# A change to a kernel

A Trainium2 kernel in raw Bass. Each change is traced through the code before it is run; then its result is given, and at the end why.

## The inputs

From the reference program:

~~~python
D_MODEL = 2048
BATCH = 1
SEQ = 512
DEPTH = 1
DEC_BATCH = 8
DEC_SEQ = 4
PAST_LEN = 4096
PAGE_SIZE = 128
D_MIX = D_MODEL
D_GLA = D_MIX // 2
GLA_HEADS = 4
GLA_DK = D_GLA // 2 // GLA_HEADS
GLA_DV = D_GLA // GLA_HEADS
GLA_RANK = 16
GLA_TAU = 16.0
GLA_CHUNK = 64
D_CONV = D_MIX // 4
CONV_W = 3
D_CM = D_MIX // 4
CM_HEADS = 4
CM_HD = D_CM // CM_HEADS
CM_CHUNK = 128
D_FF = ((8 * D_MODEL + 3 * 256 - 1) // (3 * 256)) * 256
EPS = 1e-6
IN_SIZES = (GLA_HEADS * GLA_DK, GLA_HEADS * GLA_DK, D_GLA, D_GLA, GLA_RANK,
            D_CONV, D_CONV, D_CONV, D_CM, D_CM)
D_IN = sum(IN_SIZES)
kernel_name = "hybrid_gla_shortconv_chunkmlp_step"
_drawn_inputs = setup_inputs
def setup_inputs(seed: int = 0) -> dict:
    key = jax.random.key(seed)
    ks = jax.random.split(key, 24)
    nrm = lambda k, s: jax.random.normal(k, s, dtype=jnp.float32)
    return {
        "x_prompt": nrm(ks[0], (BATCH, SEQ, D_MODEL)),
        "x_sample": nrm(ks[1], (DEC_BATCH, DEC_SEQ, D_MODEL)),
        "state_gla": nrm(ks[2], (DEPTH, DEC_BATCH, GLA_HEADS, GLA_DK, GLA_DV)),
        "state_conv": nrm(ks[3], (DEPTH, DEC_BATCH, CONV_W - 1, D_CONV)),
        "norm1_g": 1.0 + 0.05 * nrm(ks[4], (DEPTH, D_MODEL)),
        "w_in": nrm(ks[5], (DEPTH, D_MODEL, D_IN)) * D_MODEL ** -0.5,
        "w_a2": nrm(ks[6], (DEPTH, GLA_RANK, GLA_HEADS * GLA_DK)) * GLA_RANK ** -0.5,
        "b_a": 0.1 * nrm(ks[7], (DEPTH, GLA_HEADS * GLA_DK)),
        "gla_g": 1.0 + 0.05 * nrm(ks[8], (DEPTH, D_GLA)),
        "conv_w": nrm(ks[9], (DEPTH, CONV_W, D_CONV)) * CONV_W ** -0.5,
        "conv_b": 0.01 * nrm(ks[10], (DEPTH, D_CONV)),
        "cm_ln_g": 1.0 + 0.05 * nrm(ks[11], (DEPTH, D_CM)),
        "cm_ln_b": 0.01 * nrm(ks[12], (DEPTH, D_CM)),
        "cm_ws": 0.1 * nrm(ks[13], (DEPTH, CM_HEADS, CM_CHUNK, CM_CHUNK)),
        "cm_bs": 1.0 + 0.1 * nrm(ks[14], (DEPTH, CM_HEADS, CM_CHUNK)),
        "w_out": nrm(ks[15], (DEPTH, D_MIX, D_MODEL)) * D_MIX ** -0.5,
        "norm2_g": 1.0 + 0.05 * nrm(ks[16], (DEPTH, D_MODEL)),
        "w_gate": nrm(ks[17], (DEPTH, D_MODEL, D_FF)) * D_MODEL ** -0.5,
        "w_up": nrm(ks[18], (DEPTH, D_MODEL, D_FF)) * D_MODEL ** -0.5,
        "w_down": nrm(ks[19], (DEPTH, D_FF, D_MODEL)) * D_FF ** -0.5,
        "final_g": 1.0 + 0.05 * nrm(ks[20], (D_MODEL,)),
    }
def setup_inputs(seed=0):
    import zlib
    import numpy as np
    out = dict(_drawn_inputs(seed))
    spreads = {}
    factors = {'gla_g': 3.239, 'conv_b': 8.0, 'cm_ln_b': 5.759, 'cm_bs': 3.194, 'norm2_g': 2.826}
    for name, (base, spread) in spreads.items():
        noise = np.random.default_rng([zlib.crc32(name.encode()), seed]).standard_normal(out[name].shape)
        drawn = base * np.exp(spread * noise) if base else spread * noise
        out[name] = __import__('jax').numpy.asarray(drawn.astype(out[name].dtype))
    for name, factor in factors.items():
        out[name] = (out[name] * factor).astype(out[name].dtype)
    return out
~~~

## The kernel

This version passes the check below. Parts that the changes do not touch are left out, as marked.

~~~python
import math
from contextlib import ExitStack
import concourse.bass as bass
from concourse import mybir
F32 = mybir.dt.float32
F32R = mybir.dt.float32r
I32 = mybir.dt.int32
ALU = mybir.AluOpType
ACT = mybir.ActivationFunctionType
P = 128
D = 2048
KT = D // P
TP = 512
DB, DS = 8, 4
TS = DB * DS
T = TP + TS
QB = P + DS
TH = T // 2
HEADS, DK, DV, RANK = 4, 128, 256, 16
CHUNK = 64
KZ = 6 * RANK + 2
NCHUNK = TP // CHUNK
PAIRS = NCHUNK // 2
DFF = 5632
FT = DFF // P
EPS = 1e-6
T_Q, T_CV, T_CONV, T_CU, T_R, N_IN = 1, 17, 21, 33, 37, 39
HK = KT // 2
CH = HK * P
RING = 4
SHIFT = 4
BACKWARD = (2, 5)
RAW = 2
NP = 7
NR = 3
NQ = NR + 6
HQ = 6
Q_ORDER = (0, 1, 2, 3, 4, None, 5, 6)
NPQ = len(Q_ORDER)
C_Q = 10
C_T = C_Q + NPQ * NQ
C_OUT = C_T + 2 * (N_IN - T_CV)
MIX_SINGLE_AT = C_OUT - 6
HP = HK // 2
PAIRS_H = (3, 3, 4, 4, 4, 4)
PAIR_AT = tuple(sum(PAIRS_H[:c]) for c in range(len(PAIRS_H)))
NCH = len(PAIRS_H)
BATCHES = KT // 4
C_B = C_OUT + NP * BATCHES
C_ST = C_B + KT
NS = FT + NCH * BATCHES
HID_FORM = (0, 3, 6, 1, 4, 2, 5)
TAIL = NS - BATCHES
C11, C22, C12, C21 = range(4)
PARTS = ((0, 1), (1, 1), (0, 0), (1, 0))
HELD = TAIL - 1
HELD_ORDER = (0, 1, 2, 5, 4)
LAST_ORDER = HELD_ORDER + (3, 3, 6, 6)
T_OF = (0, 3, 1, 2)
T_LAST = HK - 1
MIX_ORDER = list(range(4, 12)) + list(range(12, KT)) + list(range(4))
HEAD_ORDER = (2, 3, 1, 0)
# ... lines 63 to 73 stand in the diff
ON_AT = tuple(C_T + i for i in (31, 32.5, 34, 35.5))
R_AT = C_T + 36
Z_BANK = (0, 1, 2, 3, 3)
WARM = 14
NV_OUT = 10
SPLIT_AT = {1: 2, 7: 3, 11: 4, 15: 5}
V_G1, V_G2, V_GF, V_GLA, V_CW, V_CB, V_LG, V_LB, NV = 0, 16, 32, 48, 56, 68, 72, 76, 80
A_KINDS = ("var1", "vt", "z", "b", "mu", "var_cm", "vvt", "p", "s", "on")
V_KINDS = A_KINDS + ("kdt", "zc", "qs")
def has_part(kinds, piece):
    return piece[0] in kinds and (kinds is V_KINDS or piece[0] != "s" or piece[1] == 1)
def mixer_plan():
    plan = {}
    for kind, places in (("var1", (VAR1_AT,)), ("z", Z_AT), ("b", B_AT), ("kdt", (KDT_AT,)), ("qs", QS_AT),
                         ("mu", (MU_AT,)), ("var_cm", (VAR_CM_AT,)), ("vvt", (VVT_AT,)), ("zc", ZC_AT), ("vt", VT_AT),
                         ("p", P_AT), ("s", S_AT), ("on", ON_AT)):
        for i, c in enumerate(places):
            plan.setdefault(c, []).append((kind, i))
    order = [piece for c in sorted(plan) for piece in plan[c]]
    return plan, order
def tile_of(c):
    return c // 2 if c < C_Q else T_CV + (c - C_T) // 2
class Count:
    def __init__(self):
        self.n = 0
    def up(self):
        self.n += 1
        return self.n
def build(nc, xT, w_alr, w_in, w_kv, w_kc, w_oa, w_out, w_gu, w_d4, w_d3, vecs, wa2, wm, wsbd, bs, s0, cbuf, ident, tri, maskA, maskS,
          bmask, yT, gla_p, gla_s, conv_o, cmv):
    with ExitStack() as ctx:
        def sb(name, shape, dt=F32):
            return ctx.enter_context(nc.sbuf_tensor(name, shape, dt))
        def sem(name):
            return ctx.enter_context(nc.semaphore(name))
        vec = sb("vec", [P, NV])
        idn = sb("idn", [P, P])
        onesf = sb("onesf", [P, P])
        rstd = sb("rstd", [P, T])
        tmp = sb("tmp", [P, 2, T])
        one = sb("one", [1, 1])
        cst = sb("cst", [P, 4, 2 + 2 * DB])
        w_raw = sb("w_raw", [P, RAW, CH])
        w_hi = sb("w_hi", [P, RING, CH + SHIFT], F32R)[:, :, 0:CH]
        w_lo = sb("w_lo", [P, RING, CH + SHIFT], F32R)[:, :, 0:CH]
        with nc.sbuf_tensor("y_first", [P, 4, HK, TH], F32) as y_first:
            pass
        op_hi = sb("op_hi", [P, KT, T], F32R)
        op_lo = sb("op_lo", [P, KT, T], F32R)
        with ExitStack() as late:
            late.enter_context(nc.sbuf_tensor("trunk_head", [P, 9, T], F32))
            hf_hi = late.enter_context(nc.sbuf_tensor("hf_hi", [P, NP, TH], F32R))
            hf_lo = late.enter_context(nc.sbuf_tensor("hf_lo", [P, NP, TH], F32R))
        trunk = sb("trunk", [P, KT, T])
        with nc.sbuf_tensor("y_second", [P, 4, HK, TH], F32) as y_second:
            pass
        with ExitStack() as late:
            sg_hi = late.enter_context(nc.sbuf_tensor("sg_hi", [P, 3, HK, TH], F32R))
            sg_lo = late.enter_context(nc.sbuf_tensor("sg_lo", [P, 3, HK, TH], F32R))
            hst = late.enter_context(nc.sbuf_tensor("hst", [P, 4, T], F32))
            w_22 = late.enter_context(nc.sbuf_tensor("w_22", [P, CH], F32))
            w_12 = late.enter_context(nc.sbuf_tensor("w_12", [P, CH], F32))
            w_s = late.enter_context(nc.sbuf_tensor("w_s", [P, CH], F32))
        with ExitStack() as late:
            th = late.enter_context(nc.sbuf_tensor("th", [P, 4, HQ, TH], F32R))
            tl = late.enter_context(nc.sbuf_tensor("tl", [P, 4, HQ, TH], F32R))
            alr_b = late.enter_context(nc.sbuf_tensor("alr_b", [P, T], F32))
            kv_22 = late.enter_context(nc.sbuf_tensor("kv_22", [P, HQ * P], F32))
            kv_12 = late.enter_context(nc.sbuf_tensor("kv_12", [P, HQ * P], F32))
            kv_s = late.enter_context(nc.sbuf_tensor("kv_s", [P, HQ * P], F32))
            kv_c = late.enter_context(nc.sbuf_tensor("kv_c", [P, CH], F32))
        with ExitStack() as states:
            s0_hi = states.enter_context(nc.sbuf_tensor("s0_hi", [P, 2, 4 * DV], F32R))
            s0_lo = states.enter_context(nc.sbuf_tensor("s0_lo", [P, 2, 4 * DV], F32R))
        with ExitStack() as late:
            late.enter_context(nc.sbuf_tensor("mix_head", [P, KT, T], F32))
            fa_hi = late.enter_context(nc.sbuf_tensor("fa_hi", [P, 3, HP, TH], F32R))
            fa_lo = late.enter_context(nc.sbuf_tensor("fa_lo", [P, 3, HP, TH], F32R))
        mix = sb("mix", [P, KT, T])
        kd = sb("kd", [P, 4, HEADS * DK])
# ... lines 154 to 254 left out
        post_v = sem("post_v")
# ... lines 256 to 350 left out
        def parts(kinds, piece):
            return sum(has_part(kinds, p) for p in order[:number(piece)])
# ... lines 353 to 411 left out
        def _(sp):
# ... lines 413 to 451 left out
            def store_s0(i):
                sp.wait_ge(post_v, parts(V_KINDS, ("s", i + 2)))
                sp.dma_start(s0_dram(gla_s, i), S0[:, i % 2, :]).then_inc(s0_out[i % 2], 16)
            def load_s0(i, again=0):
# ... lines 456 to 459 left out
                else:
                    sp.wait_ge(chunk_done, C_T)
# ... lines 462 to 496 left out
            for c in range(C_T, C_OUT):
                if c == C_T + 6:
                    sp.wait_ge(chunk_done, C_T)
                    sp.dma_start(wa2s, wa2).then_inc(wa_in, 16)
                if c == C_T + 14:
# ... lines 502 to 504 left out
                if c == C_T + 15:
# ... lines 506 to 513 left out
                if c == P_AT[-1] + 10:
                    sp.wait_ge(post_v, parts(V_KINDS, ("p", PAIRS - 1)))
# ... lines 516 to 526 left out
                if c == C_T:
                    sp.wait_ge(lo_ready, split_q(NPQ * (NQ - 1) + 4))
                    sp.dma_start(w_raw[:, 0, :], w_in[2 * 4]).then_inc(w_landed[0], 16)
                elif c == C_T + 1:
                    sp.wait_ge(s_kv_made, 4 * NQ - 1)
                    sp.dma_start(w_raw[:, 1, :], w_in[2 * 4 + 1]).then_inc(w_landed[1], 16)
                else:
                    load(c, w_in[c - C_T + 2 * 4], c)
# ... lines 535 to 673 left out
            nc.gpsimd.affine_select(out=wsb[:], in_=wsb[:], compare_op=ALU.is_ge, fill=0.0, base=0,
                                    pattern=[[0, 4], [1, TS]], channel_multiplier=-1).then_inc(zeroed, 1)
            for i, a in enumerate((1, 0)):
                pool.wait_ge(factor, i + 1)
                pool.wait_ge(y_scaled, KT + 4 * i)
                for k in range(NV_OUT, KT, 2):
                    y = trunk[:, k:k + 2, a * TH:(a + 1) * TH]
                    nc.gpsimd.tensor_tensor(y_out[a][k // HP][:, k % HP:k % HP + 2, :], y, rstd[:, a * TH:(a + 1) * TH].unsqueeze(1).to_broadcast([P, 2, TH]),
                                            ALU.mult).then_inc(out_p, 1)
        @block.scalar
        def _(act):
            own, took = Count(), Count()
            def chain(ins):
                ins.then_inc(a_own, 1)
                act.wait_ge(a_own, own.up())
            def load_tables(function):
                chain(nc.scalar.activation(one[:], one[:], function))
            def load_log():
                nc.scalar.preload_act_table_set("natural_log_exp_and_others")
            def take():
                act.wait_ge(v_to_a, took.up())
            def split_hi(c, slot):
                act.wait_ge(w_landed[slot % RAW], landed(c, slot))
                if not isinstance(c, int) or c >= 6:
                    act.wait_ge(chunk_done, c - 3)
                nc.scalar.copy(w_hi[:, slot % RING, :], w_raw[:, slot % RAW, :]).then_inc(hi_ready, 1)
            act.dma_start(vec[:], vecs).then_inc(consts_in, 16)
            act.dma_start(w_raw[:, 0, 0:CH // 2], w_in[0][:, 0:CH // 2]).then_inc(first_in, 16)
            act.wait_ge(zeroed, 1)
            load_tables(ACT.Sqrt)
            act.wait_ge(consts_in, 16)
            for k in range(KT):
                if k in (0, 2):
                    act.wait_ge(x_single[k // 2], 16)
                else:
                    act.wait_ge(x_in[k // 2], 16)
                nc.scalar.mul(op_hi[:, k, :], trunk[:, k, :], vec[:, V_G1 + k:V_G1 + k + 1]).then_inc(op_h, 1)
                if k == 0:
                    act.wait_ge(first_in, 16)
                    nc.scalar.copy(w_hi[:, 2, 0:CH // 2], w_raw[:, 0, 0:CH // 2]).then_inc(first_hi, 1)
                elif k == 1:
                    act.wait_ge(alr_w_in, 16)
                    act.wait_ge(zeroed, 3)
                    nc.scalar.copy(alw[:, :, 0:RANK], al_raw.rearrange("p (k m) -> p k m", k=KT)).then_inc(alr_hi, 1)
                    act.wait_ge(w_landed[0], landed(2, 2))
                    nc.scalar.copy(w_hi[:, 2, CH // 2:], w_raw[:, 0, CH // 2:]).then_inc(hi_ready, 1)
                elif k in SPLIT_AT:
                    split_hi(SPLIT_AT[k], SPLIT_AT[k])
            def early(out, src):
                nc.scalar.copy(two(out), src).then_inc(acc_free, 1)
            def t_hi_kv(i):
                at, end = GROUPS[i]
                act.wait_ge(kvt_made, 3 * (i + 1))
                nc.scalar.copy(th[:, :, at:end, :], xg[:, at:end, :, :].rearrange("p i b t -> p b i t")).then_inc(kvt_h, 1)
            act.wait_ge(alr_w, 1)
            for k in range(KT):
                if k >= 2:
                    act.wait_ge(sq_add, k - 1)
                nc.scalar.activation(tmp[:, k % 2, :], trunk[:, k, :], ACT.Square).then_inc(sq_done, 1)
                if k < 2 * HQ:
                    act.wait_ge(op_rdy, k + 1)
                    nc.scalar.mul(trunk[:, k, :], trunk[:, k, :], vec[:, V_G1 + k:V_G1 + k + 1]).then_inc(x_scaled, 1)
                if k == HK:
                    split_hi(6, 6)
                    act.wait_ge(chunk_done, 4)
                    early(alr, g23[0:2 * RANK, :, 0:TH])
                    early(q_first, accv(1))
                if k in (9, 12):
                    split_hi(4 + k // 3, 4 + k // 3)
                if k == 13:
                    act.wait_ge(chunk_done, 6)
                    act.wait_ge(kvt_rdy, 1)
                    early(qT[:, 1, :], accv(2))
                if k in (7, 11):
                    t_hi_kv(k // 4 - 1)
            def split_s0_hi(i):
                act.wait_ge(s0_in[i % 2], 16 * (i // 2 + 1))
                if i >= 2:
                    act.wait_ge(inter, number(("qs", i - 2)))
                if i == 0:
# ... lines 754 to 759 stand in the diff
                for e in range(2):
                    nc.scalar.activation(osq[:, e, :], mix[:, 2 * HEAD_ORDER[h] + e, :], ACT.Square).then_inc(osq_a, 1)
            def post(kind, i):
                if kind in ("z", "var_cm", "on"):
                    load_log()
                act.wait_ge(inter, number((kind, i)))
                last = None
                if kind == "var1":
                    last = nc.scalar.activation(two(rstd[:]), g01[:, :, 0:TH], ACT.Sqrt, bias=EPS, scale=1.0 / D)
                elif kind == "vt":
                    if i:
                        last = nc.scalar.copy(v[:, 4 * i - 2:4 * i, :, :], g23[:].rearrange("p a (j e) -> p a j e", j=4))
                elif kind == "z":
                    js = range(4) if i == 0 else (4,)
                    rows = P if i == 0 else TS
                    for j in js:
                        last = nc.scalar.activation(loga[0:rows, j, :], g[Z_BANK[j]][0:rows, :], ACT.Abs)
                    chain(last)
                    for j in js:
                        last = nc.scalar.activation(loga[0:rows, j, :], loga[0:rows, j, :], ACT.Exp, scale=-1.0)
                    chain(last)
                    for j in js:
                        last = nc.scalar.activation(loga[0:rows, j, :], loga[0:rows, j, :], ACT.Ln, bias=1.0)
                        if j < 3:
                            last.then_inc(a_to_v, 1)
                elif kind == "b":
                    w = 4 * (P if i < 4 else TS)
                    nc.scalar.activation(ex_p[:, 0:w], g[0][:, 0:w], ACT.Exp).then_inc(a_to_v, 1)
                    nc.scalar.activation(ex_n[:, 0:w], g[0][:, 0:w], ACT.Exp, scale=-1.0).then_inc(a_to_v, 1)
                    take()
                    last = nc.scalar.activation(ex_g[:, 0:w], ex_g[:, 0:w], ACT.Exp)
                elif kind == "mu":
                    for h in range(4):
                        take()
                        if h >= 2:
                            act.wait_ge(cm_add, h - 1)
                        last = nc.scalar.activation(cmq[:, h % 2, :], mix[:, 12 + h, :], ACT.Square)
                        if h < 3:
                            last.then_inc(cm_sq, 1)
                elif kind == "var_cm":
                    chain(nc.scalar.activation(two(lnb[:]), g23[:, :, 0:TH], ACT.Ln, bias=EPS, scale=1.0 / (4 * P)))
                    last = nc.scalar.activation(lnb[:], lnb[:], ACT.Exp, scale=-0.5)
                elif kind == "vvt":
                    act.wait_ge(post_v, parts(V_KINDS, ("var_cm", 0)))
                    act.dma_start(cmv, mix[:, 12:16, TP:T]).then_inc(cmv_out, 16)
                    nc.scalar.copy(vvt[:, 2, :], g[2])
                    last = nc.scalar.copy(vvt[:, 3, :], g[3])
                elif kind == "p":
                    last = nc.scalar.copy(mix[:, 0:8, P * i:P * (i + 1)],
                                          g01[:].rearrange("p a (s t) -> p (a s) t", s=4))
                elif kind == "s":
                    if i == 1:
                        nc.scalar.copy(vs4[0:TS, :], vs)
                        nc.scalar.copy(vs4[2 * TS:3 * TS, :], vs).then_inc(a_to_v, 1)
                        last = nc.scalar.copy(mix[:, 0:8, TP:T], g[0][:, 0:8 * TS].rearrange("p (s t) -> p s t", s=8))
                elif kind == "on":
                    chain(nc.scalar.activation(two(orstd), g01[:, :, 0:TH], ACT.Ln, bias=EPS, scale=1.0 / DV))
                    last = nc.scalar.activation(orstd, orstd, ACT.Exp, scale=-0.5)
                if last is None:
                    last = act.nop()
                last.then_inc(post_a, 1)
                if kind == "on" and i < 3:
                    out_squares(i + 1)
            def evac(t):
                if T_CV <= t < T_CONV:
                    take()
                    m = mix[:, 12 + t - T_CV, :]
                    nc.scalar.activation(m, m, ACT.Gelu).then_inc(gelu_done, 1)
                elif t >= T_CU:
                    gate_tile(t - T_CU, ACT.Gelu if t < T_R else ACT.Silu)
            def op_hi_tile(k):
                if k < KT - 2:
                    act.wait_ge(mix_done, k - 3)
                act.wait_ge(chunk_done, C_OUT)
                nc.scalar.copy(op_hi[:, k, :], mix[:, MIX_ORDER[k], :]).then_inc(op_h, 1)
            def mix_single_hi():
                act.wait_ge(mix_done, 4)
                act.wait_ge(front_done, 2 * NR)
                act.wait_ge(post_v, parts(V_KINDS, order[-1]))
                act.wait_ge(inter, number(order[-1]))
# ... lines 840 to 923 left out
            for i in range(4):
# ... lines 925 to 927 left out
                split_hi(C_T + i, C_T + i)
            for c in range(C_T, C_OUT):
# ... lines 930 to 947 left out
                if c == OSQ_AT:
                    act.wait_ge(post_v, parts(V_KINDS, ("p", PAIRS - 1)))
                    act.wait_ge(post_a, parts(A_KINDS, ("p", PAIRS - 1)))
                    out_squares(0)
                split_hi(c + 4, c + 4)
                if c == R_AT:
                    act.wait_ge(r_in, 16)
                    for i in range(2 * NR):
                        nc.scalar.activation(trunk[:, KT - 2 * NR + i, :], trunk[:, KT - 2 * NR + i, :], ACT.Silu)\
# ... lines 957 to 1028 left out
            def silu_gate(q):
                act.wait_ge(gate_in, q + 1)
                nc.scalar.activation(gate, gate, ACT.Silu).then_inc(gate_act, 1)
# ... lines 1032 to 1080 left out
            load_tables(ACT.Sqrt)
# ... lines 1082 to 1129 left out
            for s in range(1, NS - 1):
                for idx in range(NP if s != HELD else len(HELD_ORDER)):
# ... lines 1132 to 1138 left out
                    if s <= FT:
                        if idx == 0 and s >= 3 and s % 2:
                            hidden_t_hi(s - 2)
                        if s == 1 and idx == 1:
                            std()
                            load_tables(ACT.Silu)
# ... lines 1145 to 1194 left out
        def _(pe):
# ... lines 1196 to 1259 left out
            def piece(kind, i):
# ... lines 1261 to 1270 left out
                elif kind == "var_cm":
                    before = order[:number(("mu", 0))]
                elif (kind, i) == ("s", 0):
                    before = order[:number(("var_cm", 0))]
                if (kind, i) == ("zc", 0):
                    pe.wait_ge(post_v, parts(V_KINDS, ("vvt", 0)))
                elif any(p[0] in V_KINDS for p in before):
                    pe.wait_ge(post_v, sum(p[0] in V_KINDS for p in before))
# ... lines 1279 to 1301 left out
                elif kind == "mu":
                    pe.wait_ge(cm_sum, 3)
                    last = ones_product(g23, lnb[:])
                elif kind == "var_cm":
# ... lines 1306 to 1432 left out
            for c in range(C_T, C_OUT):
# ... lines 1434 to 1607 left out
        def _(dve):
# ... lines 1609 to 1722 left out
            def post(kind, i):
                dve.wait_ge(inter, number((kind, i)))
                last = None
                if kind == "var1":
                    dve.wait_ge(post_a, parts(A_KINDS, (kind, i)))
# ... lines 1728 to 1730 left out
                elif kind == "z":
                    for j in (range(4) if i == 0 else (4,)):
# ... lines 1733 to 1735 left out
                        else:
                            dve.wait_ge(post_a, parts(A_KINDS, (kind, i)))
# ... lines 1738 to 1740 left out
                elif kind == "b":
# ... lines 1742 to 1761 left out
                    dve.wait_ge(post_a, parts(A_KINDS, (kind, i)))
# ... lines 1763 to 1770 left out
                        nc.vector.tensor_tensor(heads(ex_g), kT[:, :, tok], heads(ex_g), ALU.mult)
                    last = nc.vector.tensor_tensor(kT[:, :, tok], kT[:, :, tok], heads(ex_n), ALU.mult)
                elif kind == "kdt":
                    chain(kd_out(4))
                    last = nc.vector.tensor_tensor(egp[:, ::2, :], egp[:, ::2, :], egp[:, 1::2, :], ALU.mult)
                elif kind == "mu":
                    for h in range(4):
                        nc.vector.scalar_tensor_tensor(out=two(mix[:, 12 + h, :]), in0=g23[:, :, 0:TH],
                                                       scalar=-1.0 / (4 * P), in1=two(mix[:, 12 + h, :]),
                                                       op0=ALU.mult, op1=ALU.add).then_inc(v_to_a, 1)
                    for h in range(4):
                        if h < 3:
                            dve.wait_ge(cm_sq, h + 1)
                        else:
                            dve.wait_ge(post_a, parts(A_KINDS, (kind, i)))
                        if h == 0:
                            last = nc.vector.tensor_copy(lnb[:], cmq[:, 0, :])
                        else:
                            dve.wait_ge(cm_add, h)
                            last = nc.vector.tensor_tensor(lnb[:], lnb[:], cmq[:, h % 2, :], ALU.add)
                        if h < 3:
                            last.then_inc(cm_add, 1)
                elif kind == "var_cm":
                    dve.wait_ge(post_a, parts(A_KINDS, (kind, i)))
                    for h in range(4):
                        last = nc.vector.scalar_tensor_tensor(out=mix[:, 12 + h, :], in0=mix[:, 12 + h, :],
                                                              scalar=vec[:, V_LG + h:V_LG + h + 1], in1=lnb[:],
                                                              op0=ALU.mult, op1=ALU.mult)
                    chain(last)
                    for h in range(4):
                        last = nc.vector.tensor_scalar(mix[:, 12 + h, :], mix[:, 12 + h, :],
                                                       vec[:, V_LB + h:V_LB + h + 1], None, ALU.add)
                elif kind == "vvt":
                    nc.vector.tensor_copy(vvt[:, 0, :], g[0])
                    last = nc.vector.tensor_copy(vvt[:, 1, :], g[1])
                elif kind == "zc":
                    if i == 0:
                        nc.vector.tensor_copy(vvts[:], g[0][0:TS, :])
                    hs = range(3) if i == 0 else (3,)
                    for h in hs:
                        last = nc.vector.tensor_tensor(
                            mix[:, 12 + h, 0:TP].rearrange("p (j t) -> p j t", j=4),
                            g[(h + 1) % 4].rearrange("p (j t) -> p j t", j=4),
                            bsb[:, h * P:(h + 1) * P].unsqueeze(1).to_broadcast([P, 4, P]), ALU.add)
                    if i == 1:
                        dve.wait_ge(cmv_out, 16)
                        for h in range(4):
                            last = nc.vector.tensor_tensor(
                                mix[:, 12 + h, TP:T].rearrange("p (b t) -> p b t", b=DB),
                                g[1][:, h * TS:(h + 1) * TS].rearrange("p (b t) -> p b t", b=DB),
                                bsb[:, h * P:h * P + DS].unsqueeze(1).to_broadcast([P, DB, DS]), ALU.add)
                elif kind == "vt":
                    if i == 1:
                        nc.vector.tensor_copy(alr_r[2 * RANK:4 * RANK, :], alr)
                        chain(nc.vector.tensor_copy(alr_r[0:2 * RANK, :], alr))
                        nc.vector.memset(f32(alr_r[6 * RANK:KZ, :]), -1.0)
                        nc.vector.tensor_tensor(alr_r[4 * RANK:6 * RANK, :], alr, f32(alr_r[0:2 * RANK, :]),
                                                ALU.subtract)
                    if i == 2:
                        dve.wait_ge(wa_in, 16)
                        dve.wait_ge(mid_in, 16 * 7)
                        chain(nc.vector.tensor_copy(wa2r, wa2s))
                        nc.vector.tensor_tensor(wa2r[2 * RANK:4 * RANK, :], wa2s[2 * RANK:4 * RANK, :],
                                                f32(wa2r[2 * RANK:4 * RANK, :]), ALU.subtract)
                        rows = slice(6 * RANK, KZ)
                        nc.vector.scalar_tensor_tensor(out=wa2r[rows, :], in0=f32(wa2r[rows, :]),
                                                       scalar=idn[rows, KZ - 1:KZ], in1=wa2s[rows, :],
                                                       op0=ALU.mult, op1=ALU.subtract)
                    if i == 0:
                        last = nc.vector.tensor_copy(vs.rearrange("t (a e) -> t a e", a=2), g01[0:TS])
                    else:
                        last = nc.vector.tensor_copy(v[:, 4 * i - 4:4 * i - 2, :, :],
                                                     g01[:].rearrange("p a (j e) -> p a j e", j=4))
                elif kind == "p":
                    for h in range(HEADS):
                        ds = g[2 + h // 2][:, (h % 2) * DV:(h % 2 + 1) * DV]
                        if i == 0:
                            last = nc.vector.tensor_copy(S[:, h, :], ds)
                        else:
                            last = nc.vector.scalar_tensor_tensor(out=S[:, h, :], in0=S[:, h, :],
# ... lines 1851 to 1856 stand in the diff
                        last = nc.vector.tensor_copy(o_tok.rearrange("t (a e) -> t a e", a=2), g01[0:2 * TS])
                elif kind == "s":
                    if i == 0:
                        for r in (0, TS):
                            nc.vector.tensor_copy(ovm[r:r + TS, :].rearrange("s (h t) -> s h t", h=HEADS),
                                                  idn[r:r + TS, r:r + TS].unsqueeze(1).to_broadcast([TS, HEADS, TS]))
                        chain(nc.vector.memset(ATs, 0.0))
                        last = nc.vector.copy_predicated(ATs, mS[2 * TS:], g[2][2 * TS:3 * TS, 0:HEADS * TS])
                    elif i == 1:
                        take()
                        for q in (1, 3):
                            nc.vector.tensor_tensor(vs4[q * TS:(q + 1) * TS, :], vs, f32(vs4[2 * TS:3 * TS, :]),
                                                    ALU.subtract)
                        last = mask_kd(0)
                    else:
                        n = i - 2
                        h, half = n // 2, n % 2
                        dve.wait_ge(s0_in[n % 2], 16 * (4 + n // 2 + 1))
                        if n + 1 < 8:
                            mask_kd(n + 1)
                        for b in range(4):
                            last = nc.vector.scalar_tensor_tensor(
                                out=S0[:, n % 2, b * DV:(b + 1) * DV], in0=S0[:, n % 2, b * DV:(b + 1) * DV],
                                scalar=egs[:, h, 4 * half + b:4 * half + b + 1],
                                in1=g[2 + b // 2][:, (b % 2) * DV:(b % 2 + 1) * DV], op0=ALU.mult, op1=ALU.add)
                elif kind == "on":
                    dve.wait_ge(post_a, parts(A_KINDS, (kind, i)))
                    if i < 3:
                        out_square_sum(i + 1)
                    for e in range(2):
                        m = 2 * HEAD_ORDER[i] + e
                        last = nc.vector.scalar_tensor_tensor(out=mix[:, m, :], in0=mix[:, m, :],
                                                              scalar=vec[:, V_GLA + m:V_GLA + m + 1], in1=orstd,
                                                              op0=ALU.mult, op1=ALU.mult)
                if last is None:
                    last = dve.nop()
                last.then_inc(post_v, 1)
            zpp = zp[:, 0:2 + TP]
            zps = zp[:, 2 + TP:].rearrange("p (b t) -> p b t", b=DB)
            def conv_tile(i):
                nc.vector.tensor_tensor(zpp[:, 2:], tmp[:, 0, 0:TP], tmp[:, 1, 0:TP], ALU.mult)
                nc.vector.tensor_tensor(zps[:, :, 2:], tmp[:, 0, TP:T].rearrange("p (b t) -> p b t", b=DB),
                                        tmp[:, 1, TP:T].rearrange("p (b t) -> p b t", b=DB), ALU.mult)
                chain(nc.vector.tensor_copy(zps[:, :, 0:2], cbs[:, i, :].rearrange("p (b t) -> p b t", b=DB)))
                mp = mix[:, 8 + i, 0:TP]
                ms = mix[:, 8 + i, TP:T].rearrange("p (b t) -> p b t", b=DB)
                for z, m, n in ((zpp, mp, TP), (zps, ms, DS)):
                    def tap(j):
                        return z[:, j:j + n] if n == TP else z[:, :, j:j + n]
                    for j in range(3):
                        w = vec[:, V_CW + 4 * j + i:V_CW + 4 * j + i + 1]
                        if j == 0:
                            chain(nc.vector.tensor_scalar(m, tap(0), w, vec[:, V_CB + i:V_CB + i + 1],
                                                          ALU.mult, ALU.add))
                        else:
                            chain(nc.vector.scalar_tensor_tensor(out=m, in0=tap(j), scalar=w, in1=m,
                                                                 op0=ALU.mult, op1=ALU.add))
                nc.vector.tensor_copy(cst[:, i, 0:2], zpp[:, TP:TP + 2])
                nc.vector.tensor_copy(cst[:, i, 2:].rearrange("p (b t) -> p b t", b=DB), zps[:, :, DS:DS + 2])
            def cm_total(j):
                dve.wait_ge(gelu_done, j)
                if j > 2:
                    dve.wait_ge(cm_sum, j - 2)
                nc.vector.tensor_tensor(lnb[:], mix[:, 12, :] if j == 2 else lnb[:], mix[:, 11 + j, :], ALU.add)\
                    .then_inc(cm_sum, 1)
            def gated(i):
                m = mix[:, 12 + i if i < 4 else i - 4, :]
                dve.wait_ge(silu_r, i + 1)
                nc.vector.tensor_tensor(m, m, tmp[:, i % 2, :], ALU.mult).then_inc(mix_done, 1)
            def evac(t):
                if t < T_CONV:
                    j = t - T_CV
                    normalised(two(mix[:, 12 + j, :]), acc[t % 2])
                    dve.wait_ge(acc_free, t + 1)
                    dve.nop().then_inc(v_to_a, 1)
                    if j >= 2:
                        cm_total(j)
                elif t < T_CU:
                    i, part = divmod(t - T_CONV, 3)
                    if part == 0 and i >= 1:
# ... lines 1937 to 1947 left out
                else:
                    i = t - T_CU
# ... lines 1950 to 2097 left out
            split_lo(C_T, C_T)
# ... lines 2099 to 2104 left out
            split_lo(C_T + 1, C_T + 1)
            kv_outputs(NQ - 1, C12)
            split_lo(C_T + 2, C_T + 2)
            kv_outputs(NQ - 1, C21)
            split_lo(C_T + 3, C_T + 3)
            nc.vector.tensor_tensor(qT[:, 0, :], q_first, rstd[:], ALU.mult)
            nc.vector.tensor_tensor(qT[:, 1:4, :], qT[:, 1:4, :], rstd[:].unsqueeze(1).to_broadcast([P, 3, T]), ALU.mult)
            for c in range(C_T, C_OUT):
                for kind, i in plan.get(c - 0.5, ()):
                    if kind in V_KINDS:
# ... lines 2115 to 2132 left out
                for kind, i in plan.get(c, ()):
                    if kind in V_KINDS:
# ... lines 2135 to 2138 left out
                if c == R_AT + 1:
                    dve.wait_ge(post_v, parts(V_KINDS, ("on", 2)))
# ... lines 2141 to 2525 left out
def kernel(**inputs):
# ... lines 2527 to 2537 left out
    parts, at = [], 0
    for n in (HEADS * DK, HEADS * DK, HEADS * DV, HEADS * DV, RANK, 512, 512, 512, 512, 512):
        parts.append(w[:, at:at + n])
        at += n
    wq, wk, wv, wr, wal, wcb, wcc, wch, wcu, wcv = parts
# ... lines 2543 to 2605 left out
~~~

## The check

Each version is built for the chip and then run in the instruction-level simulator with its race detector on. The run must end, and the outputs must be finite and agree with the reference within bounds. A version can fail by a data race, a semaphore race, a deadlock, NaN or inf, wrong values, a read of memory that it has not written, or a refusal by the build. The simulator fills memory that was never written with NaN and refuses most reads of bytes that still belong to an earlier tile.

## Change 1, to the kernel above

~~~diff
--- before.py
+++ after.py
@@ -63,11 +63,11 @@
 GROUPS = ((0, 2), (2, 4), (4, 6))
 VAR1_AT = 8
 VT_AT = tuple(C_T + i for i in range(3))
-Z_AT = (C_T + 3, C_T + 7)
-B_AT = tuple(C_T + i for i in (5, 6.5, 8, 9.5, 11))
-KDT_AT = C_T + 12.5
+Z_AT = (C_T + 3, C_T + 6)
+B_AT = tuple(C_T + i for i in (5, 7, 8.5, 10, 11.5))
+KDT_AT = C_T + 13
 QS_AT = tuple(C_T + 14 + i for i in range(8))
-MU_AT, VAR_CM_AT, VVT_AT, ZC_AT = C_T + 16.5, C_T + 18.5, C_T + 23, (C_T + 24, C_T + 25)
+MU_AT, VAR_CM_AT, VVT_AT, ZC_AT = C_T + 17.5, C_T + 19.5, C_T + 23, (C_T + 24, C_T + 25)
 S_AT = (C_T + 20, C_T + 22) + tuple(C_T + i for i in (26.5, 27.5, 28.5, 29.5, 30.5, 32, 33, 34.5))
 P_AT = tuple(C_T + 26 + i for i in range(4))
 OSQ_AT = C_T + 29
@@ -754,6 +754,8 @@
                     act.wait_ge(inter, number(("kdt", 0)))
                 nc.scalar.copy(s0_hi[:, i % 2, :], S0[:, i % 2, :]).then_inc(s0_split_h, 1)
             def gate_tile(i, function):
+                if i == T_R - T_CU:
+                    load_tables(ACT.Silu)
                 take()
                 nc.scalar.activation(tmp[:, i % 2, :], tmp[:, i % 2, :], function).then_inc(silu_r, 1)
             def out_squares(h):
@@ -1851,6 +1853,8 @@
                                                                   scalar=egp[:, 2 * i, h:h + 1], in1=ds,
                                                                   op0=ALU.mult, op1=ALU.add)
                 elif kind == "qs":
+                    if i == 4:
+                        dve.wait_ge(post_v, parts(V_KINDS, ("mu", 0)))
                     if i % 2 and i < 7:
                         last = query_blocks(i // 2 + 1)
                     if i == 7:
~~~

### Trace

1. Hunks.
 - Constants: second `z` moves from C_T+7 to +6. `b` goes from 5, 6.5, 8, 9.5, 11 to 5, 7, 8.5, 10, 11.5. `kdt` moves 12.5→13, `mu` 16.5→17.5, `var_cm` 18.5→19.5. These touch `order`, thus `inter`, `post_v`, `post_a`, `v_to_a`, `a_to_v`, banks `g`, and `loga`, `lnb`, `cmq`.
 - `gate_tile`: one activation on `one` before `take()` when i == 4, through `a_own`.
 - DVE `post("qs", 4)`: a wait on `post_v`.

2. Plan rebuilt by hand. Old: z0, b0, b1, z1, b2, b3, b4, kdt, qs0, qs1, qs2, mu, qs3, qs4, var_cm, qs5, qs6, s0, qs7. New: z0, b0, z1, b1, b2, b3, b4, kdt, qs0, qs1, qs2, qs3, mu, qs4, qs5, var_cm, qs6, s0, qs7. At C_T+20 `qs` is inserted before `s`, as the loop in `mixer_plan` lists it. All new positions are multiples of 0.5, so `plan.get(c - 0.5)` and `plan.get(c)` reach every piece.

3. Does z1 before b1 upset a counter? ACT `z` increments `a_to_v` only under `if j < 3`; z1 has j = 4 and adds none. Its completion is `post_a`, for which DVE waits by `parts(A_KINDS, (kind, i))`, recomputed from `order`. z1 fills `loga[0:32, 4]`, used for the sample block, so it still precedes b4. Closed for counters. z1 uses bank 3; PE's waits for `z` and `b` are in left-out lines 1261-1270. In both orders z1 sits directly behind one `b` piece and before the next, but the omitted bank rule cannot be checked.

4. Does `take()` still pair with the right increment? Takes near here belong to evac of tiles 17 to 20 and to `b`. Tile 20 ends with chunk C_T+7. Old b1 was in the half slot of c=C_T+7, new b1 in its integer slot. ACT and DVE both derive positions from `plan`; the evac position within ACT's loop is left out (930-947). b0 stays at an integer slot on odd C_T+5, the same kind of slot that b1 now has, so an evac-first loop on both sides keeps the pairing. From C_T+8 to C_T+31, ACT evac shows no take for conv tiles, so b2, b3, b4 and the four takes of `mu` follow in sequence. No visible mismatch.

5. Is the new DVE wait reachable? `parts(V_KINDS, ("mu", 0))` counts V pieces through `mu`. `mu` is issued at c=C_T+18 in the half slot and qs4 in the integer slot of the same c. All counted increments therefore come from instructions already issued by DVE, the last being `mu`'s own. With i=4 `query_blocks` is not called, and the next call is at qs5, behind this wait. It adds ordering and no cycle.

6. Can `mu` itself stall? PE waits `cm_sum` 3, reached in evac of tile 21, chunks earlier. DVE then gives four `v_to_a`; ACT squares h=0 and 1, and h=2 needs `cm_add` 1, which DVE issues after `cm_sq` 1. Order: square 0, copy, square 1, add, and so on; the last uses `post_a`. It closes.

7. Banks around `mu` and `var_cm`: `mu` writes g23, DVE reads it, then `var_cm` rewrites g23 after waiting `order[:number(("mu", 0))]`. That covers the DVE read. ACT reads g23 for Ln; s0 writes g[2] after waiting through `var_cm`, whose DVE part waits `post_a` of `var_cm`. Between `mu` and `var_cm` there were two qs pieces, qs3 and qs4; now there are two, qs4 and qs5. Between `var_cm` and s0 only qs6 remains. `lnb` is complete at `mu`'s `post_v` before PE's `var_cm` reads it. Closed, save the bank of `qs`, which is not printed.

8. Query blocks: qs4 uses the block made at qs3. Should the PE rule for qs4 cover earlier order entries, qs3 lies before `mu` and `post_v` counts in sequence. No loss seen.

9. `gate_tile`: T_R − T_CU = 4, one call, at tile 37. `chain` increments and waits `a_own` on ACT, with `own.up()` counting it. `one` was already used by `load_tables(ACT.Sqrt)` after `zeroed`, so it is written. A later load at `load_tables(ACT.Sqrt)` also chains. b1's Exp may follow a Gelu without `load_log`; the Trainium skill's ScalarE page says the compiler places a load before activations that need one. A cost only.

10. KDT at 13 still precedes qs0 at 14, and b4 at 11.5 precedes it.

11. Weighing: no certain fault. The riskiest access is `mu`'s shared g23 and `lnb` in their new place among the qs pieces; `var_cm`'s explicit `before` and the new `post_v` wait close it. Residual risk is a hidden PE rule tied to the old order. Forecast: passes.

Verdict before the run: it passes the check (chance of passing: 77 in 100).

### Result

The version failed with a semaphore race.

~~~text
SemaphoreRace: PE (I-8208) waits for semaphore $130 post_v >= 20, which can be met by DVE (I-17273) (incremented it to 20) and also by DVE (I-17276) (incremented it to 21): on hardware the wait may pass after either.
~~~

## Trying a fix

PE's wait for `post_v` >= 20 can be met by DVE's increment to 20 or by the one to 21. Every piece counts in `V_KINDS`: the new order gives `mu` 17, `qs4` 18, `qs5` 19, `var_cm` 20, `qs6` 21, `s0` 22. The count of 20 is what `before = order[:number(("var_cm", 0))]` yields for `s0`. An even `qs` has no vector work, so `qs6` ends in `dve.nop()`, which can increment while the last `tensor_scalar` of `var_cm` is still running. Moving `var_cm` to C_T+19.5 set this off: it used to be followed by `qs5`, which calls `query_blocks(3)`. The repair here is to order 21 after 20. The change already guards the same pairing of `mu` and `qs4`; a matching wait in `qs6` keeps the new places.

~~~diff
--- before.py
+++ after.py
@@ -1854,6 +1854,6 @@
                                                                   op0=ALU.mult, op1=ALU.add)
                 elif kind == "qs":
-                    if i == 4:
-                        dve.wait_ge(post_v, parts(V_KINDS, ("mu", 0)))
+                    if i in (4, 6):
+                        dve.wait_ge(post_v, parts(V_KINDS, ("mu" if i == 4 else "var_cm", 0)))
                     if i % 2 and i < 7:
                         last = query_blocks(i // 2 + 1)
~~~

In `qs6` DVE now waits for `post_v` >= 20 before its nop, so the increment to 21 follows the increments that PE counts. All 20 come from pieces that DVE issued earlier, so no cycle arises, and no total changes. `qs0` and `qs2` keep their predecessors `kdt` and `qs1`. The remaining risk is a second fault in the left-out PE rules for `z`, `b` or `qs`, which the moved places could expose; it weighs little. Chance of passing: 84 in 100.

The patched version passed the check.

The run confirms that the wait in `qs6` removes the race; it shows nothing of a chip, where the patched version was not run. The patch cures the fault: the increment to 21 now follows the one to 20. It keeps every moved place and gives up only the chance for the nop of `qs6` to overtake `var_cm`. The nops of `qs0` and `qs2` still have no such wait, and the check passed with them.

## Why change 1 failed

The deciding rule comes from the Trainium skill's PSUM page: a nop runs on the sequencer, which waits only for the dispatch of earlier engine instructions, not for their completion. Before the change, `qs5` stood behind `var_cm`, and its `query_blocks` supplied `last`; engine instructions on the strict FIFO follow in order, which orders the increment of `qs5` behind that of `var_cm`, but does not by itself order the later nop of `qs6`. The body of `query_blocks` is left out, so that it returns such an instruction is inferred.

On a chip the early pass is real, but harm is unclear: the DVE part of `var_cm` touches no `g` bank, and the nop is behind its `post_a` wait, after ACT's Ln read.

The trace in hindsight. Step 8 went wrong with "`post_v` counts in sequence", and step 7 called the `var_cm`-to-`s0` handover closed on that footing. Both assumed that increments on DVE arrive in issue order.

Step 7 had even noted that "only qs6 remains" after `var_cm`, without asking what `qs6` issues. Step 5 tested the new wait only for a cycle, not for its purpose: it holds back the nop of `qs4`, which now directly follows `mu`. The same question put to `var_cm` finds `qs6` unguarded, and the patched version adds the wait there.

Step 11 weighed the banks and `lnb` around `mu`, and the new wait does guard the count of 17 there; it says nothing of 20. Step 11 also saw the residual risk in a hidden PE rule, but the rule that failed, the `before` of `s0`, is printed. Step 2's order was right, and gave the numbers needed.

To carry over. When pieces sharing one counting semaphore are reordered, check for each waited value that every later increment is ordered after the wait or after the increments that the wait counts. A nop that merely stands behind engine work in program order is ordered after neither.
